# A change to a kernel

A Trainium2 kernel in raw Bass. Each change is traced through the code before it is run; then its result is given, and at the end why.

## The inputs

From the reference program:

~~~python
D_MODEL = 1024
BATCH = 1
SEQ = 512
DEPTH = 2
BRANCH_WIDTH = 512
N_BRANCHES = 3
SWA_Q_HEADS = 8
SWA_KV_HEADS = 2
SWA_GROUP = SWA_Q_HEADS // SWA_KV_HEADS
SWA_HEAD_DIM = BRANCH_WIDTH // SWA_Q_HEADS
WINDOW = 128
N_BUCKETS = 32
MAX_DISTANCE = 128
CONV_CHANNELS = BRANCH_WIDTH
CONV_WIDTH = 31
MLA_HEADS = 8
MLA_Q_RANK = 256
MLA_KV_RANK = 128
MLA_NOPE_DIM = 64
MLA_ROPE_DIM = 32
MLA_V_DIM = BRANCH_WIDTH // MLA_HEADS
ROPE_THETA = 10000.0
Q_BLOCK = 128
D_FF = 4 * D_MODEL
EPS = 1e-6
NEG_INF = -1e30
IN_SPLIT_SIZES = (
    SWA_Q_HEADS * SWA_HEAD_DIM,
    SWA_KV_HEADS * SWA_HEAD_DIM,
    SWA_KV_HEADS * SWA_HEAD_DIM,
    2 * CONV_CHANNELS,
    MLA_Q_RANK,
    MLA_KV_RANK,
    MLA_ROPE_DIM,
    N_BRANCHES * D_MODEL,
)
IN_COLS = sum(IN_SPLIT_SIZES)
IN_SPLIT_POINTS = tuple(sum(IN_SPLIT_SIZES[: i + 1]) for i in range(len(IN_SPLIT_SIZES) - 1))
GRID_W = 64
CTX_LEN = 256
F32 = jnp.float32
A_HEADS = 4
A_QK_DIM = 64
A_V_DIM = 2 * A_QK_DIM
def setup_inputs(seed=0):
    out = dict(first_inputs(seed))
    for name, value in second_inputs(seed + 1).items():
        if name != "x":
            out[name + "_2"] = value
    return out
def setup_inputs(seed=0):
    import zlib
    import numpy as np
    out = dict(_drawn_inputs(seed))
    spreads = {}
    factors = {'swa_sinks': 8.0,
     'g_q_norm': 8.0,
     'g_kv_norm': 5.289,
     'b_dw': 2.92,
     'b_conv_ln': 5.789,
     'l0_norm1_2': 4.492,
     'l0_lam_q1_2': 5.845,
     'l0_lam_k1_2': 3.059,
     'l0_lam_q2_2': 8.0,
     'l0_lam_k2_2': 8.0,
     'l0_subln_2': 5.529,
     'l0_w2_f_2': 8.0,
     'l0_w2_b_2': 8.0,
     'l0_a0_2': 8.0,
     'l0_lnx_w_2': 8.0,
     'l0_lnx_b_2': 30.43,
     'l1_norm1_2': 2.926,
     'l1_norm2_2': 3.063,
     'l1_conv_b_2': 28.349,
     'l1_a_log_f_2': 3.648,
     'l1_d_skip_2': 64.0,
     'l1_ssm_norm_2': 25.604,
     'l1_gk_b_f_2': 8.0,
     'l1_gk_b_b_2': 8.0,
     'l1_gla_norm_2': 8.0,
     'l0_norm2_2': 4.138}
    for name, (base, spread) in spreads.items():
        noise = np.random.default_rng([zlib.crc32(name.encode()), seed]).standard_normal(out[name].shape)
        drawn = base * np.exp(spread * noise) if base else spread * noise
        out[name] = __import__('jax').numpy.asarray(drawn.astype(out[name].dtype))
    for name, factor in factors.items():
        out[name] = (out[name] * factor).astype(out[name].dtype)
    return out
~~~

## The kernel

This version passes the check below. Parts that the changes do not touch are left out, as marked.

~~~python
import math
from contextlib import ExitStack
import numpy as np
import concourse.bass as bass
from concourse import mybir
F32 = mybir.dt.float32
F32R = mybir.dt.float32r
I32 = mybir.dt.int32
ALU = mybir.AluOpType
ACT = mybir.ActivationFunctionType
AX = mybir.AxisListType.X
P = 128
BANK = 512
D_MODEL, SEQ, CTX, DEPTH, D_FF = 1024, 512, 256, 2, 4096
# ... lines 15 to 18 left out
def _const_table():
    parts, at, col = [], {}, 0
# ... lines 21 to 26 left out
        at[name] = (col, a.shape[1])
# ... lines 28 to 38 left out
        for to in (64, 96):
# ... lines 40 to 55 left out
    row, to = i[:, None] % 64, np.arange(64)[None, :]
# ... lines 57 to 60 left out
    for l in range(6):
        b = 1 << l
        pair = row // (2 * b) == to // (2 * b)
        lower, upper = pair & (row // b > to // b), pair & (row // b < to // b)
# ... lines 65 to 87 left out
        self.cleared = None
# ... lines 89 to 99 left out
        self.block = self.cm.__enter__()
        closing = self.closing
        @self.block.gpsimd
        def _(pool):
            for _, handle in closing:
                pool.sem_clear(handle)
# ... lines 106 to 108 left out
        for cm, _ in self.closing:
# ... lines 110 to 129 left out
        at = -(-self.nc.sbuf_base // 32) * 32
# ... lines 131 to 137 left out
        at, width = CONST_AT[name]
# ... lines 139 to 152 left out
class Split:
# ... lines 154 to 180 left out
    def load(self, sp, pair, source):
        sp.dma_start(self.raw[:, pair % 2], source).then_inc(self.landed[pair % 2], 16)
# ... lines 183 to 219 left out
def gemm(kit, name, weights, n_cols, rhs, tokens, evacuate, engine="scalar", following=None, settle=None, **places):
# ... lines 221 to 229 left out
    with Split(kit, name, tokens, **places) as split:
        summed = ph.sem(f"{name}_summed")
        emptied = ph.sem(f"{name}_emptied")
        with ph as block:
            @block.sync
            def _(sp):
                if split.fetch is None:
                    split.load(sp, 0, weights[:, :, 0:256])
                    split.load(sp, 1, weights[:, :, 256:512])
                def turn(i, pairs):
                    for s in range(pairs):
                        sp.wait_ge(split.w_ready, i * 4 + (2 * s - 2))
                        split.load(sp, s, weights[:, :, bass.ds(i * 512 + s * 256, 256)])
                full = n // 4
                if full > 1:
                    with sp.Fori(1, full) as i:
# ... lines 246 to 251 left out
            def _(pe):
# ... lines 253 to 261 left out
                if full > 1:
                    with pe.Fori(1, full) as i:
# ... lines 264 to 269 left out
            def _(act):
# ... lines 271 to 280 left out
                with act.Fori(0, turns) as i:
# ... lines 282 to 284 left out
            def _(dve):
# ... lines 286 to 297 left out
                with dve.Fori(0, turns) as i:
# ... lines 299 to 317 left out
            def _(sp):
                early(sp)
        if store is not None:
            @block.sync
            def _(sp):
                for j in range(tiles):
                    sp.wait_ge(scaled, j + 1)
                    sp.dma_start(store[:, j, :], out[:, j, :]).then_inc(ended, 16)
                sp.wait_ge(ended, 16 * tiles)
        @block.scalar
        def _(act):
            for j in range(tiles):
                act.activation(squares[:, j, 0:tokens], x[:, j, 0:tokens], ACT.Square).then_inc(squared, 1)
            act.activation(kit.stat[:, 63:64], kit.const("ones")[:, 0:1], ACT.Sqrt)
            act.wait_ge(stepped, 1)
            act.activation(stat, stat, ACT.Sqrt).then_inc(rooted, 1)
            if shift:
                for n, (t0, w) in enumerate(spans):
                    for j in range(tiles):
                        act.wait_ge(scaled, n * tiles + j + 1)
                        act.activation(out[:, j, t0:t0 + w], out[:, j, t0:t0 + w], ACT.Identity,
                                       bias=shift(j, n)).then_inc(ended, 1)
# ... lines 340 to 393 left out
def attention(kit, name, units, p_buf, pt_buf, small, beside=()):
# ... lines 395 to 416 left out
    with ph as block:
# ... lines 418 to 453 left out
        def _(dve):
# ... lines 455 to 473 left out
            for u in range(n + 2):
                works = beside[u * len(beside) // n:(u + 1) * len(beside) // n]
# ... lines 476 to 513 left out
            def _(sp):
                early(sp)
        @block.tensor
        def _(pe):
            for b in range(blocks):
                if b >= 8:
                    pe.wait_ge(taken, b - 7)
                for c in range(4):
                    mm = pe.transpose(ps[:, b % 8, c * P:(c + 1) * P], y_tok[:, b, c * P:(c + 1) * P],
                                      kit.const("ident"))
                mm.then_inc(turned, 1)
        @block.vector
        def _(dve):
            for b in range(blocks):
                dve.wait_ge(turned, b + 1)
                src, dst = ps[:, b % 8, :].rearrange("p (c n) -> p c n", c=4), out[:, 0:4, b * P:(b + 1) * P]
                if place:
                    for c in range(4):
                        op = place(dve, c, src[:, c, :], dst[:, c, :], b)
                elif gain is not None:
                    op = dve.tensor_scalar(dst, src, gain, None, ALU.mult)
                else:
                    op = dve.tensor_copy(dst, src)
                op.then_inc(taken, 1)
# ... lines 538 to 547 left out
def opening(kit, d, x2, pack_sb, cols, cvec, cos_sin, bias_dram):
# ... lines 549 to 554 left out
    with ExitStack() as ctx:
# ... lines 556 to 573 left out
        with ph as block:
# ... lines 575 to 596 left out
            def _(pool):
                pool.memset(masked[:, :], MASKED).then_inc(blank, 1)
                pool.memset(cvec[:, :, :], 0.0).then_inc(zeroed, 1)
# ... lines 600 to 616 left out
            def _(pe):
                pe.wait_ge(cut, 2)
                for c in range(chunks):
                    if c % 8 == 0:
                        pe.wait_ge(compared, c // 8 + 1)
                    if c >= 8:
                        pe.wait_ge(taken, c - 7)
                    x = reached[:, c // 8 % 2, c % 8 * BANK:(c % 8 + 1) * BANK]
                    pe.matmul(ps[:, c % 8, :], spread_hi[:, :], x, start=True, stop=False)
                    pe.matmul(ps[:, c % 8, :], spread_lo[:, :], x, start=False, stop=True).then_inc(made, 1)
            @block.vector
            def _(dve):
# ... lines 629 to 659 left out
                freq, quarter, lead = (kit.const("mla_freq", rows)[:, n:n + 1] for n in range(3))
# ... lines 661 to 663 left out
                chain(dve.tensor_scalar(turns[rows, :], angle[rows, :], 1.0 / (2 * math.pi), quarter,
# ... lines 665 to 673 left out
class Gates:
# ... lines 675 to 688 left out
    def load(self, sp, n):
        if n >= GATE_TILES:
            return
        at = AT_CKV + n * P if n < 2 else AT_GATES + (n - 2) * P
        if n >= 2:
            sp.wait_ge(self.ready, n - 1)
        sp.dma_start(self.raw[:, n % 2], self.w_in[:, :, at:at + P]).then_inc(self.landed[n % 2], 16)
# ... lines 696 to 702 left out
    def first(self, sp):
        self.load(sp, 0)
        self.load(sp, 1)
# ... lines 706 to 750 left out
    def sp(self, sp, halves):
        for n in self.finished(halves):
            self.load(sp, n + 4)
# ... lines 754 to 772 left out
def grouped_attention(kit, name, groups, gates, plan, taps, taps_per_group, y, opening=None, beside=None,
# ... lines 774 to 784 left out
        at = u % 2 * 24 + 4 * k
# ... lines 786 to 789 left out
    with ph as block:
# ... lines 791 to 793 left out
        def _(sp):
            for u in range(n + 1):
                gates.sp(sp, plan[u][0])
                gates.sp(sp, plan[u][1])
                if beside:
                    beside.sync(sp, u, adjusted)
            if closing:
                closing(sp)
        @block.tensor
        def _(pe):
            for u in range(n + 1):
# ... lines 805 to 821 left out
                if beside:
                    beside.tensor(pe, u)
# ... lines 824 to 832 left out
                if u >= 1 and u - 1 in lasts:
                    b = lasts.index(u - 1)
# ... lines 835 to 842 left out
        def _(act):
            for u in range(n + 1):
# ... lines 845 to 857 left out
                if beside:
                    beside.scalar(act, u)
# ... lines 860 to 869 left out
                if u >= 1 and u - 1 in lasts:
                    b = lasts.index(u - 1)
# ... lines 872 to 876 left out
        def _(dve):
            chain = Chain(dve, stepped)
            for u in range(n + 1):
# ... lines 880 to 908 left out
                if beside:
                    beside.vector(dve, u)
# ... lines 911 to 947 left out
def window_attention(kit, proj, pack, gates, taps, plan, load_bias, biased, bias, side, u, kpe, cos_sin, y):
# ... lines 949 to 954 left out
    beside = WindowBeside(kit, gates, load_bias, kpe, cos_sin, latent_keys, gated)
    def opening(block):
        @block.sync
        def _(sp):
            gates.load(sp, 2)
            gates.load(sp, 3)
            gates.sp(sp, (0, 1))
        @block.gpsimd
        def _(pool):
            for kb in keys:
                pool.memset(kb[:, 0:P], 0.0)
            pool.memset(values[:, 0, :], 0.0)
            pool.memset(kpe, 0.0)
            pool.memset(u[:, :, 0:TAPS - 1], 0.0).then_inc(padded, 1)
            pool.wait_ge(padded, 1)
            pool.wait_ge(beside.placed, 1)
            for hd in range(1, MLA_HEADS):
                pool.tensor_copy(latent_keys[64:P, hd, :], latent_keys[64:P, 0, :])
        @block.tensor
        def _(pe):
            for b in range(BLOCKS):
                mm = pe.transpose(ps[:, 7, b * P:(b + 1) * P], proj[:, N_V, b * P:(b + 1) * P], kit.const("ident"))
            mm.then_inc(turned, 1)
            gates.multiply(pe, (0, 1))
            pe.wait_ge(padded, 1)
            pe.wait_ge(swapped, 1)
            pe.wait_ge(valued, 2)
        @block.scalar
        def _(act):
            gates.round(act, 0)
            act.activation(keys[1][0:64, P:], proj[64:128, N_K, :], ACT.Copy)
            act.activation(keys[1][64:128, P:], proj[0:64, N_K, :], ACT.Copy).then_inc(swapped, 1)
            gates.round(act, 1)
            for c in range(4):
                act.activation(proj[:, N_U + 4 + c, :], proj[:, N_U + 4 + c, :], ACT.Sigmoid).then_inc(bent, 1)
            gates.act(act, (0, 1))
            act.wait_ge(padded, 1)
# ... lines 992 to 1029 left out
    grouped_attention(kit, "window", groups, gates, plan, taps, 8, y, opening, beside)
# ... lines 1031 to 1041 left out
            def _(sp):
                following(sp)
            @block.scalar
            def _(act):
                for c in range(4):
                    act.wait_ge(centred, c + 1)
                    act.activation(sq[:, c, :], y[:, c, :], ACT.Square).then_inc(squared, 1)
                act.activation(kit.stat[:, 63:64], kit.const("ones")[:, 0:1], ACT.Sqrt)
                act.wait_ge(stepped, 1)
                act.activation(stat, stat, ACT.Sqrt).then_inc(rooted, 1)
                act.activation(kit.stat[:, 62:63], kit.const("ones")[:, 0:1], ACT.Sigmoid)
                for c in range(4):
                    act.wait_ge(normed, c + 1)
                    act.activation(sq[:, c, :], y[:, c, :], ACT.Sigmoid, bias=pack("b_ln", c)).then_inc(bent, 1)
# ... lines 1056 to 1122 left out
        def _(pool):
            pool.wait_ge(q_landed, 96)
            turned = w_q.rearrange("p k h n -> p (k h) n")[:, :, 96:112]
            pool.tensor_scalar(turned, turned, -1.0, None, ALU.mult).then_inc(negated, 1)
# ... lines 1127 to 1245 left out
class MergeLoads:
# ... lines 1247 to 1254 left out
    def weights(self, sp, pair):
        s, t = pair // 4, pair % 4
        sp.dma_start(self.raw[:, pair % 2], self.w_branch[:, 4 * s:4 * s + 4, t * 256:(t + 1) * 256])\
            .then_inc(self.landed[pair % 2], 16)
# ... lines 1259 to 1279 left out
        def _(sp):
            sp.wait_ge(w_ready, 2)
            loads.weights(sp, 2)
            for n in range(3, MERGE_UNITS):
                sp.wait_ge(bent, n - 2)
                loads.logit(sp, n)
                if n % 2 == 0 and n // 2 + 1 < MERGE_UNITS // 2:
                    sp.wait_ge(w_ready, n)
                    loads.weights(sp, n // 2 + 1)
            following(sp)
# ... lines 1290 to 1366 left out
def first_block(kit, x, d, bias_dram, logits, cos_sin, pack2_sb, cvec, mods):
    nc, ph = kit.nc, kit.ph
    with ExitStack() as ctx:
# ... lines 1370 to 1380 left out
        with nc.Fori(0, DEPTH) as layer:
# ... lines 1382 to 1384 left out
                def _(sp):
                    sp.dma_start(pack_sb[:, :], d["pack1"][bass.ds(layer, 1)].rearrange("a p n -> (a p) n"))\
                        .then_inc(loaded, 16)
                    sp.wait_ge(loaded, 16)
# ... lines 1389 to 1406 left out
                    staged = mb("gates_staged", [P, 3, SEQ], F32, attending)
                    side = mb("window_side", [P, 1920], F32, attending)
                    bias = mb("window_bias", [P, 2, SWA_HEADS, 2 * P], F32, attending)
                    flat = proj[:, :, :].rearrange("p k n -> p (k n)")
                    gates = Gates(kit, w_in, (h_hi, h_lo), staged, logits, ys[2][:, 3, :], ys[2][:, 2, :])
                    taps = Taps(kit, pack, u, ys[1])
                    biased, bias_held = zip(*(ph.held_sem(f"bias_landed{s}") for s in range(2)))
                    def load_bias(sp, b):
                        sp.dma_start(bias[:, b % 2, :, :], bias_dram[b].rearrange("h q k -> q h k"))\
                            .then_inc(biased[b % 2], 16)
                    def following(sp):
                        gates.first(sp)
                        load_bias(sp, 0)
                        load_bias(sp, 1)
                    gemm(kit, "project", w_in, 2048, h, SEQ,
                         lambda act, j, banks: act.activation(flat[:, bass.ds(j * SEQ, SEQ)], banks[0], ACT.Copy),
                         fetch=fetch, in_place=h_hi, low_place=h_lo, following=following)
                    ph.live.extend(bias_held)
                    window_attention(kit, proj, pack, gates, taps, window_plan, load_bias, biased, bias, side, u,
                                     ys[2][:, 2, :], cos_sin, ys[0])
                    queries = bias[:, :, :, :].rearrange("p a h n -> p (a h n)").rearrange("p (h n) -> p h n", n=SEQ)
                    latent_prepare(kit, proj, pack, gates, taps, w_q_up, w_kv_up, cos_sin, ys[2], queries)
                    ph.live.append(taps.held)
                    latent_attention(kit, proj, gates, taps, latent_plan, queries, ys[2])
                with ExitStack() as merging:
                    merged = mb("merged", [P, KD, SEQ], F32, merging)
                    with ExitStack() as weighing:
                        slots = mb("gate_logits", [P, 3, SEQ], F32, weighing)
                        bent = mb("gate", [P, 3, SEQ], F32, weighing)
                        product = mb("gated", [P, 2, SEQ], F32, weighing)
                        ys_lo = [mb(f"merge_y_lo{n}", [P, 4, SEQ], F32R, weighing) for n in range(3)]
                        loads = MergeLoads(kit, gates, w_branch, logits)
                        loads.place(slots)
                        fetch = first_weights(kit, "mix_out", w_out)
                        ph.live.extend(gates.held)
                        conv_finish(kit, pack, ys[1], loads)
                        ph.live.extend(loads.held)
                        merge_branches(kit, ys, ys_hi, ys_lo, loads, merged, bent, product, fetch)
                    def add_to_x(dve, j, banks):
                        at = x[:, bass.ds(j, 1), :].rearrange("p a n -> p (a n)")
                        return dve.tensor_tensor(at, at, banks[0], ALU.add)
                    gemm(kit, "mix_out", w_out, D_MODEL, merged[:, :, :], SEQ, add_to_x, engine="vector", fetch=fetch)
            fetch = first_weights(kit, "mlp", w_up)
            norm(kit, "mlp_norm", x, KD, SEQ, lambda j, n: pack("g_mlp", j), h, early=fetch)
            with ExitStack() as modulating:
                at = PACK2_AT["mod_b0"]
                biases = pack2_sb[:, at:at + 96].rearrange("p (a n) -> p a n", a=2)[:, bass.ds(layer, 1), :]
                own = mods[:, bass.ds(layer, 1), :, :].rearrange("p a n e -> p (a n) e")
                modulation = Modulation(kit, modulating, layer_rows(d["mod_w"], layer),
                                        biases.rearrange("p a n -> p (a n)"), cvec, own)
                mlp(kit, "mlp", w_up, w_down, h, SEQ, add_to_x, fetch=fetch, beside=modulation)
                modulation.finish()
            with ph:
                pass
def mlp(kit, name, w_up, w_down, h, tokens, add_to_x, in_place=None, fetch=None, beside=None):
    nc, ph, ps = kit.nc, kit.ph, kit.ps
    quarters, up, tiles = D_FF // 1024, 8, 16
    spans = spans_of(tokens)
    room = 4
    def banks(t):
        b = t % room * len(spans)
        return [ps[:, b + s, 0:w] for s, (_, w) in enumerate(spans)]
    with Split(kit, name, tokens, in_place, fetch=fetch) as split, ExitStack() as ctx:
        def sb(suffix, shape, dtype):
            return ctx.enter_context(nc.sbuf_tensor(f"{name}_{suffix}", shape, dtype))
        hidden_hi, hidden_lo = (sb(n, [P, up, tokens], F32R) for n in ("hidden_hi", "hidden_lo"))
        relu, squares = sb("relu", [P, 2, tokens], F32), sb("squares", [P, tokens], F32)
        summed, relued, squared, rounded, ready, added = (ph.sem(f"{name}_{s}") for s in (
            "summed", "relued", "squared", "hidden_rounded", "hidden_ready", "added"))
        with ph as block:
            @block.sync
            def _(sp):
                def load(q, pair):
                    if pair < 4:
                        split.load(sp, pair, w_up[:, :, bass.ds(q * 1024 + pair * 256, 256)])
                    else:
                        split.load(sp, pair, w_down[:, bass.ds(q * KD, KD), (pair - 4) * 256:(pair - 3) * 256])
                def quarter(q, first):
                    for pair in range(8):
                        if not first or pair >= 2:
# ... lines 1487 to 1494 stand in the diff
                        quarter(q, False)
                else:
                    with sp.Fori(1, quarters) as q:
                        quarter(q, False)
            @block.tensor
            def _(pe):
                def quarter(q, first):
                    for t in range(tiles):
                        if 4 <= t < 12:
                            pe.wait_ge(relued, q * up + (t - 3))
                        elif t >= 12:
                            pe.wait_ge(added, q * up + (t - 11))
                        elif not first:
                            pe.wait_ge(added, q * up + (t - 3))
                        arriving = None
                        if t == 0 and first:
                            arriving = lambda k: pe.wait_ge(split.x_ready, k + 1)
                        if t == up:
                            arriving = lambda k: pe.wait_ge(ready, q * up + (k + 1))
                        x = (split.x_hi, split.x_lo) if t < up else (hidden_hi, hidden_lo)
                        split.multiply(pe, q, t, x, banks(t), spans, tiles, arriving).then_inc(summed, 1)
                        if beside and t in (5, 10, 15):
                            beside.multiply(pe, q, t // 5 - 1)
                quarter(0, True)
                if beside:
                    for q in range(1, quarters):
                        quarter(q, False)
                else:
                    with pe.Fori(1, quarters) as q:
                        quarter(q, False)
            @block.scalar
            def _(act):
                split.round_weights(act, 0, 0, tiles)
                split.round_x(act, h)
                split.round_weights(act, 0, 1, tiles)
                def quarter(q, first, last):
                    for t in range(tiles):
# ... lines 1532 to 1537 stand in the diff
                            for (t0, w), bank in zip(spans, banks(t)):
                                ins = act.activation(relu[:, t % 2, t0:t0 + w], bank, ACT.Relu)
                            ins.then_inc(relued, 1)
# ... lines 1541 to 1548 stand in the diff
                split.rest_of_weights(dve, 0, 0, tiles)
                split.rest_of_x(dve, h)
                split.rest_of_weights(dve, 0, 1, tiles)
                def quarter(q, first, last):
                    for t in range(tiles):
                        if not last or t < tiles - 2:
                            split.rest_of_weights(dve, q, t + 2, tiles)
                        if t < up:
                            if not first or t >= 1:
                                dve.wait_ge(ready, q * up + t)
                            dve.wait_ge(relued, q * up + (t + 1))
                            dve.tensor_tensor(squares[:, :], relu[:, t % 2, :], relu[:, t % 2, :], ALU.mult)\
                                .then_inc(squared, 1)
                            dve.wait_ge(squared, q * up + (t + 1))
                            dve.wait_ge(rounded, q * up + (t + 1))
                            dve.tensor_tensor(hidden_lo[:, t, :], squares[:, :], hidden_hi[:, t, :].bitcast(F32),
                                              ALU.subtract).then_inc(ready, 1)
                        else:
                            if not first:
                                dve.wait_ge(added, q * up + (t - up + 1 - up))
                            dve.wait_ge(summed, q * tiles + (t + 1))
                            add_to_x(dve, t - up, banks(t)).then_inc(added, 1)
                quarter(0, True, False)
                with dve.Fori(1, quarters - 1) as q:
                    quarter(q, False, False)
                quarter(quarters - 1, False, True)
W = CTX + 1 + SEQ
WS = CTX + 2 + SEQ
T2 = CTX + SEQ
EVEN_A, EVEN_B = 1536, 1792
RW_R, RW_K, RW_V, RW_WA, RW_G = 0, 4, 8, 12, 13
DECAY = -math.exp(-0.5)
LAM_INIT = 0.8 - 0.6 * math.exp(0.0)
GN_EPS = 64e-5
PACK2 = [("mod_b0", 48), ("mod_b1", 48), ("n1_0", 8), ("n2_0", 8), ("n1_1", 8), ("n2_1", 8), ("final", 8),
         ("g_final", 8), ("c", 16), ("lam", 4), ("subln", 1), ("mu", 14), ("w0_f", 4), ("w0_b", 4), ("a0", 4),
         ("k_k", 4), ("k_a", 4), ("r_k", 4), ("lnx_w", 4), ("lnx_b", 4), ("conv_w", 40), ("conv_b", 8),
         ("dt_bias", 16), ("a_log", 16), ("d_skip", 4), ("ssm_norm", 4), ("gk_b", 4), ("gla_norm", 1)]
PACK2_AT = {n: sum(w for _, w in PACK2[:i]) for i, (n, _) in enumerate(PACK2)}
PACK2_WIDTH = sum(w for _, w in PACK2)
class Steps:
    def __init__(self, done, *names):
        self.done, self.names, self.i = done, names, None
    def value(self, turn, name):
        return turn * len(self.names) + (self.names.index(name) + 2)
    def before(self, turn):
        return turn * len(self.names) + 1
def over(column_block, n):
    return column_block.unsqueeze(1).broadcast_to([P, n, column_block.shape[-1]])
def along(columns, n):
    return columns.unsqueeze(2).broadcast_to([columns.shape[0], columns.shape[1], n])
class Modulation:
    def __init__(self, kit, ctx, weights, biases, cvec, mods):
        self.kit, self.weights, self.biases, self.cvec, self.mods = kit, weights, biases, cvec, mods
        self.chunks = ctx.enter_context(kit.nc.sbuf_tensor("mod_chunks", [P, 2, 2, 2048], F32))
        self.landed, held = zip(*(kit.ph.held_sem(f"mod_landed{s}") for s in range(2)))
        self.used, more = kit.ph.held_sem("mod_used")
        self.held = held + (more,)
    def load(self, sp, q, i):
        n = 3 * q + i
        if n >= 2:
            sp.wait_ge(self.used, n - 1)
        sp.dma_start(self.chunks[:, n % 2], self.weights[:, 2 * q:2 * q + 2, i * 2048:(i + 1) * 2048])\
            .then_inc(self.landed[n % 2], 16)
    def multiply(self, pe, q, i):
        n = 3 * q + i
        pe.wait_ge(self.landed[n % 2], 16 * (n // 2 + 1))
        for k in range(2):
            for j in range(4):
                mm = pe.matmul(self.kit.ps[32 * j:32 * j + 32, 4 + i, :], self.cvec[:, 2 * q + k, :],
                               self.chunks[:, n % 2, k, j * 512:(j + 1) * 512],
                               start=(q == 0 and k == 0), stop=(q == 3 and k == 1))
        mm.then_inc(self.used, 1)
    def finish(self):
        kit, ph, ps = self.kit, self.kit.ph, self.kit.ps
        ph.live.extend(self.held)
        rows = self.chunks[:, 0].rearrange("p k n -> p (k n)")[:, 0:1536].rearrange("p (i n) -> p i n", i=3)
        taken, turned = ph.sem("mod_taken"), ph.sem("mod_turned")
        with ph as block:
            @block.scalar
            def _(act):
                for i in range(3):
                    act.activation(rows[:, i, :], ps[:, 4 + i, :], ACT.Copy).then_inc(taken, 1)
            @block.tensor
            def _(pe):
                for i in range(3):
                    pe.wait_ge(taken, i + 1)
                    for b in range(4):
                        mm = pe.transpose(ps[:, i, b * P:(b + 1) * P], rows[:, i, b * P:(b + 1) * P], kit.const("ident"))
                    mm.then_inc(turned, 1)
            @block.vector
            def _(dve):
                for i in range(3):
                    dve.wait_ge(turned, i + 1)
                    for n in range(2):
                        src = ps[:, i, :].rearrange("p (b j e) -> p j b e", b=4, j=4)[:, :, :, n]
                        out = self.mods[:, 16 * i:16 * i + 16, n].rearrange("p (j b) -> p j b", j=4)
                        bias = self.biases[:, 16 * i:16 * i + 16].rearrange("p (j b) -> p j b", j=4)
                        dve.tensor_tensor(out, src, bias, ALU.add)
# ... lines 1648 to 1652 left out
        def _(dve):
            for m, (g, at) in enumerate(((g1, 8), (g2, 32))):
                dve.tensor_scalar(gains[:, m, :, :], mods[:, at:at + 8, :], 1.0, None, ALU.add).then_inc(stepped, 1)
                dve.wait_ge(stepped, 2 * m + 1)
                dve.tensor_tensor(gains[:, m, :, :], gains[:, m, :, :], along(g, 2), ALU.mult).then_inc(stepped, 1)
# ... lines 1658 to 1680 left out
            def _(sp):
                sp.dma_start(axial[:, :], axial_dram).then_inc(loaded, 16)
                sp.wait_ge(loaded, 16)
# ... lines 1684 to 1700 left out
            def _(pool):
                pool.wait_ge(loaded, 16)
                for c in range(8):
                    pool.wait_ge(rotated, c + 1)
                    pool.tensor_tensor(proj[:, c, CTX:], proj[:, c, CTX:], cos, ALU.mult).then_inc(cosined, 1)
# ... lines 1706 to 1723 left out
            def _(act):
                act.wait_ge(lam_summed, 1)
                act.activation(lam[:, 2:4], ps[:, 7, 0:2], ACT.Exp).then_inc(lam_exped, 1)
                for b in range(blocks):
                    act.wait_ge(v_turned, b + 1)
                    act.activation(values[:, b, :], ps[:, 4 + b % 3, :], ACT.Copy).then_inc(v_taken, 1)
# ... lines 1730 to 1775 left out
            def _(act):
                for b in range(blocks):
                    act.activation(squares[:, b, :], y_tok[:, b, :], ACT.Square).then_inc(squared, 1)
                act.activation(kit.stat[:, 63:64], kit.const("ones")[:, 0:1], ACT.Sqrt)
                act.wait_ge(normed, 1)
                act.activation(stats, stats, ACT.Sqrt).then_inc(rooted, 1)
# ... lines 1782 to 1793 left out
        at = PACK2_AT[name] + c
# ... lines 1795 to 1800 left out
        def _(sp):
            for m, (w, rows) in enumerate(((w_dram[0], slice(0, 64)), (w_dram[1], slice(0, 64)),
                                           (w_dram[2], slice(64, 128)))):
                sp.dma_start(w2[rows, m, :], w).then_inc(loaded, 16)
            sp.wait_ge(loaded, 48)
# ... lines 1806 to 1886 left out
def rwkv_scan(kit, f, cum, kk, b_neg, y_out, decays, bearer):
# ... lines 1888 to 1908 left out
        t.before = t.decay[:, :, 0:64] if t.fwd else t.decay[:, :, 1:65]
# ... lines 1910 to 1942 left out
        turn(0, 0, before=False)
        for i in range(1, chunks[0]):
            turn(i, 0)
        turn(0, 1, before=(chunks[0] - 1, 0))
# ... lines 1947 to 1956 left out
        n, at = (CTX // 64, 0) if part == 0 else (SEQ // 64, CTX + 1)
        return i * 64 + at if t.fwd else i * -64 + (at + 64 * (n - 1))
    with ph as block:
        @block.tensor
        def _(pe):
# ... lines 1962 to 2011 left out
            for t in dirs:
                pe.wait_ge(zeroed[dirs.index(t)], 1)
# ... lines 2014 to 2100 left out
        at = PACK2_AT[name] + c
# ... lines 2102 to 2112 left out
        def _(sp):
            sp.dma_start(g2, g2_dram).then_inc(loaded, 16)
            following(sp)
            sp.wait_ge(loaded, 16)
# ... lines 2117 to 2164 left out
        def _(act):
            for c in range(4):
                act.wait_ge(subtracted, c + 1)
                act.activation(sq[:, c, :], centred[:, c, :], ACT.Square).then_inc(squared, 1)
            act.activation(kit.stat[:, 63:64], kit.const("ones")[:, 0:1], ACT.Sqrt)
            act.wait_ge(stepped, 1)
            act.activation(stat, stat, ACT.Sqrt).then_inc(rooted, 1)
            act.wait_ge(stepped, 2)
            for c in range(4):
                act.activation(wide[:, c, :].rearrange("p (n e) -> p n e", e=64), along(by_head[:, c, :], 64),
                               ACT.Copy).then_inc(widened, 1)
# ... lines 2176 to 2223 left out
        at = PACK2_AT[name] + c
        return pack2(slice(at, at + 1))
    def cols(name, n, c=0):
        at = PACK2_AT[name] + c
# ... lines 2228 to 2253 left out
                def _(sp):
                    sp.dma_start(w_small[:, :, 0:16], w_in[:, :, AT_DT:AT_GLA]).then_inc(loaded, 16)
                    sp.dma_start(w_small[:, :, 16:32], w_in[:, :, AT_GD:AT_GD + 16]).then_inc(loaded, 16)
                    sp.wait_ge(loaded, 32)
# ... lines 2258 to 2271 left out
                def _(pool):
                    for at in (0, 2 + CTX, width - 2):
                        ins = pool.memset(raw[:, :, at:at + 2], 0.0)
                    ins.then_inc(padded, 1)
# ... lines 2276 to 2453 left out
            def _(sp):
                following(sp)
            @block.vector
            def _(dve):
                for c in range(4):
                    dve.tensor_tensor(y[:, c, 0:SEQ], y[:, c, 0:SEQ], gate[:, c, :], ALU.mult).then_inc(gated, 1)
        norm(kit, "ssm_group", y[:, 0:4, 0:SEQ], 4, SEQ, lambda j, n: col("ssm_norm", j), y[:, 0:4, 0:SEQ],
             squares=ring[:, 0:4 * SEQ].rearrange("p (c n) -> p c n", c=4), group=2)
def first_write(order, c, i, d):
    other = order[1 - d].index(c)
# ... lines 2464 to 2466 left out
def gla_branch(kit, h, gd, pack2, w_in, gk_up, y, fetch, following):
# ... lines 2468 to 2470 left out
        at = PACK2_AT[name] + c
        return pack2(slice(at, at + n))
    with ExitStack() as ctx:
# ... lines 2474 to 2493 left out
            def _(sp):
                for d in range(2):
                    sp.dma_start(up[:, d, :], gk_up[d]).then_inc(loaded, 16)
                sp.wait_ge(loaded, 32)
            @block.tensor
            def _(pe):
                pe.wait_ge(loaded, 32)
                for m in range(4):
                    for n, (t0, w) in enumerate(spans_of(T2)):
                        mm = pe.matmul(ps[:, 2 * m + n, 0:w], up[:, m // 2, (m % 2) * P:(m % 2 + 1) * P],
                                       gd[0:16, t0:t0 + w], start=True, stop=True)
                    mm.then_inc(summed, 1)
            @block.scalar
            def _(act):
                chain = Chain(act, acts)
                for m in range(4):
                    act.wait_ge(summed, m + 1)
                    for n, (t0, w) in enumerate(spans_of(T2)):
                        ins = act.activation(cum[m // 2][:, m % 2, t0:t0 + w], ps[:, 2 * m + n, 0:w], ACT.Identity,
                                             bias=cols("gk_b", 1, m))
                    chain(ins)
                    chain(act.activation(soft[:, m, :], cum[m // 2][:, m % 2, :], ACT.Abs))
                    chain(act.activation(soft[:, m, :], soft[:, m, :], ACT.Exp, scale=-1.0))
                    act.activation(soft[:, m, :], soft[:, m, :], ACT.Ln, bias=1.0).then_inc(softened, 1)
# ... lines 2518 to 2571 left out
        with ph as block:
            @block.tensor
            def _(pe):
# ... lines 2575 to 2607 left out
                for part, n in parts:
                    with pe.Fori(0, n) as i:
# ... lines 2610 to 2614 left out
            def _(act):
                def step(t, turn, at, part, name):
# ... lines 2617 to 2634 left out
                    else:
                        act.wait_ge(t.pe.done, t.pe.value(turn, "out"))
                        out = outs[dirs.index(t)][:, :, bass.ds(at - CTX, 64)]
# ... lines 2638 to 2645 left out
                for part, n in parts:
                    with act.Fori(0, n) as i:
# ... lines 2648 to 2652 left out
            def _(dve):
# ... lines 2654 to 2690 left out
                for part, n in parts:
                    with dve.Fori(0, n) as i:
# ... lines 2693 to 2700 left out
            def _(sp):
                following(sp)
            @block.vector
            def _(dve):
                for c in range(4):
                    dve.tensor_tensor(y[:, 4 + c, 0:SEQ], y[:, 4 + c, 0:SEQ], y_back[:, c, :], ALU.add)
                for c in range(4):
                    dve.wait_ge(bent, c + 1)
                    dve.tensor_tensor(proj[:, GLA_G + c, CTX:], proj[:, GLA_G + c, CTX:], half[:, c, :], ALU.mult)
            @block.scalar
            def _(act):
                for c in range(4):
                    act.activation(half[:, c, :], proj[:, GLA_G + c, CTX:], ACT.Sigmoid).then_inc(bent, 1)
# ... lines 2714 to 2737 left out
        def shift(which, lat_only=False):
# ... lines 2739 to 2761 left out
                    def _(dve):
                        for at in (0, CTX + 1, W + 1):
                            dve.memset(f[:, :, at:at + 1], 0.0)
# ... lines 2765 to 2822 left out
def build(nc, d):
    with ExitStack() as ctx:
# ... lines 2825 to 2835 left out
        with ExitStack() as first:
            cos_sin = first.enter_context(nc.sbuf_tensor("rope_cos_sin", [P, SEQ], F32))
# ... lines 2838 to 2912 left out
~~~

## The check

Each version is built for the chip and then run in the instruction-level simulator with its race detector on. The run must end, and the outputs must be finite and agree with the reference within bounds. A version can fail by a data race, a semaphore race, a deadlock, NaN or inf, wrong values, a read of memory that it has not written, or a refusal by the build. The simulator fills memory that was never written with NaN and refuses most reads of bytes that still belong to an earlier tile. The race detector takes semaphore waits and drains, with what follows from them, as order. Queue order serves between TensorE's matmuls and transposes, except in the row-tile case below; on another engine it does not order a compute instruction's write after an earlier compute instruction's read, whatever the distance. It also counts as data races, when nothing orders them, two engines on one PSUM bank and 32-partition quadrant, reads included; two matmuls from different row tiles of one tiling mode into one bank and quadrant; and two Pool instructions in which different Q7 cores both read or both write the same 16 partitions, the cores being counted from each operand's start partition. A wait on an engine's compute instruction covers its earlier compute instructions. Most reads of SBUF or PSUM bytes last written under another tensor's name are refused, padding included.

## Change 1, to the kernel above

~~~diff
--- before.py
+++ after.py
@@ -1487,8 +1487,6 @@
                             sp.wait_ge(split.w_ready, q * tiles + (2 * pair - 2))
                         if not first or pair >= 2 or split.fetch is None:
                             load(q, pair)
-                        if beside and pair in (1, 3, 5):
-                            beside.load(sp, q, pair // 2)
                 quarter(0, True)
                 if beside:
                     for q in range(1, quarters):
@@ -1532,6 +1530,8 @@
                         act.wait_ge(summed, q * tiles + (t + 1))
                         if not last or t < tiles - 2:
                             split.round_weights(act, q, t + 2, tiles)
+                        if beside and t in (1, 3, 8):
+                            beside.load(act, q, (1, 3, 8).index(t))
                         if t < up:
                             if not first or t >= 2:
                                 act.wait_ge(squared, q * up + (t - 1))
@@ -1541,8 +1541,12 @@
                             act.wait_ge(relued, q * up + (t + 1))
                             act.activation(hidden_hi[:, t, :], relu[:, t % 2, :], ACT.Square).then_inc(rounded, 1)
                 quarter(0, True, False)
-                with act.Fori(1, quarters - 1) as q:
-                    quarter(q, False, False)
+                if beside:
+                    for q in range(1, quarters - 1):
+                        quarter(q, False, False)
+                else:
+                    with act.Fori(1, quarters - 1) as q:
+                        quarter(q, False, False)
                 quarter(quarters - 1, False, True)
             @block.vector
             def _(dve):
~~~

### Trace

1. The hunks, in order.
- Hunk 1 removes from the sync queue `if beside and pair in (1, 3, 5): beside.load(sp, q, pair // 2)`. It touches `mod_chunks`, semaphores `landed[0..1]` and the wait on `used`.
- Hunk 2 adds to the scalar queue `if beside and t in (1, 3, 8): beside.load(act, q, (1, 3, 8).index(t))`, placed after the `summed` wait and after `round_weights`.
- Hunk 3 unrolls the scalar middle quarters in Python when `beside` is set. When it is not, `act.Fori` stays.

2. Are all twelve loads issued, each once? The scalar calls are `quarter(0, True, False)`, then q = 1 and 2 from `range(1, quarters - 1)` with quarters = 4096 // 1024 = 4, then `quarter(3, False, True)`. Each meets t = 1, 3 and 8, and `.index(t)` gives i = 0, 1, 2. So n = 3q + i runs 0..11 in order, matching `beside.multiply(pe, q, t // 5 - 1)` at t = 5, 10, 15. The new load sits outside the `not last` condition, so q = 3 also issues its three.

3. Can the scalar queue block for ever on `self.used`? The wait is `used >= n - 1`, meaning multiplies 0..n-2.
- q = 0: n = 0 and n = 1 have no wait. n = 2 at t = 8 waits for 1. Multiply 0 comes after PE tile 5, and the scalar queue has already passed `summed >= 9`, so PE has finished tile 8, which it issues later. Matmuls complete in program order, as the Trainium skill's TensorE page states, so `used` is already 1.
- q = 1: n = 3 at t = 1 waits for 2, and multiply 1 followed tile 10 of q = 0. n = 4 at t = 3 waits for 3, and multiply 2 followed tile 15 of q = 0. `summed >= 18` and `summed >= 20` are beyond both. n = 5 at t = 8 waits for 4, which is multiply 3 after tile 5 of q = 1.
- q = 3: n = 9, 10, 11 wait for 8, 9, 10, and multiplies 7, 8, 9 precede the tiles already awaited.
The waits on this queue therefore add no new dependency.

4. Can PE wait for a load that the scalar queue reaches only after PE goes on? PE needs chunk 3q after its tile 5, while the load stands at scalar t = 1, needing only PE tile 1. Chunk 3q+1 is needed after tile 10 and loaded at t = 3. Chunk 3q+2 is needed after tile 15 and loaded at t = 8. Between t = 1 and t = 8 the scalar waits are `squared >= q * up + (t - 1)` and `relued`. These concern earlier tiles, and the vector queue's `ready` and `squared` chain does not read `landed` or `used`. No cycle appears.

5. Does a DMA overwrite a slot still being read? Load n writes `self.chunks[:, n % 2]`, last read by multiply n-2. That multiply's final `mm.then_inc(self.used, 1)` takes `used` to n-1, awaited on the issuing queue right before `dma_start`. The same chain orders it after DMA n-2, since multiply n-2 began with its `landed` wait. For n = 11, slot 1 was read by multiply 9, and `used >= 10` covers it.

6. Could increments mix on `landed`? Each slot's semaphore has one DMA in flight: n = 2 starts after multiply 0 has waited for 16, then raises it to 32, which multiply 2 awaits as 16 * (2 // 2 + 1) = 32. The last values are 96 each. PE awaits all of them inside the block, so no DMA outlives it; `finish` then passes the held semaphores to `ph.live`.

7. Is a scalar-queue DMA legal? It moves [128, 2, 2048] FP32 from DRAM to SBUF without a cast, plain HWDGE, which the Trainium skill's DMA page allows from ACT. Two 8 KiB runs per partition are far below the descriptor limit. `self.weights` carries `layer` from `nc.Fori(0, DEPTH)`, an all-engine loop variable also used in vector operands; the body of `layer_rows` is left out.

8. Does the removed block leave sync short of an order? Sync's own loads keep `split.w_ready`, guarding `split.raw`; `used` guarded only the chunks. On the unrolled scalar side, q becomes a plain integer, as quarters 0 and 3 already pass it to `round_weights`. The vector queue's `Fori` issues the same counts as before. PSUM banks do not move: tiles use 0..3, modulation 4..6.

9. Weighing: no ordering fault or cycle was found. The riskiest access is the DMA into `chunks[:, n % 2]` from the scalar queue, closed by `sp.wait_ge(self.used, n - 1)`, which now runs on that queue. What remains is the unseen lowering of the layer offset on ACT. The forecast is a pass.

Verdict before the run: it passes the check (chance of passing: 91 in 100).

### Result

The version passed the check. It also gave the right result on a Trainium2 chip.

## Why change 1 passed

A near version failed with a semaphore race:

~~~text
SemaphoreRace: Pool (I-7912) drains, which waits for semaphore $237 mod_landed0_137 to reach 192, the software DGE's count for the DMAs it queued on it, but the semaphore is at 96 after being decremented or cleared without a dma_reset: on hardware Pool is still waiting (dma_reset the semaphore before clearing it).
~~~

From that version to this one:

~~~diff
--- before.py
+++ after.py
@@ -1495,10 +1495,4 @@
                     with sp.Fori(1, quarters) as q:
                         quarter(q, False)
-            if beside:
-                @block.gpsimd
-                def _(pool):
-                    for q in range(quarters):
-                        for i in range(3):
-                            beside.load(pool, q, i)
             @block.tensor
             def _(pe):
@@ -1537,4 +1531,6 @@
                         if not last or t < tiles - 2:
                             split.round_weights(act, q, t + 2, tiles)
+                        if beside and t in (1, 3, 8):
+                            beside.load(act, q, (1, 3, 8).index(t))
                         if t < up:
                             if not first or t >= 2:
@@ -1546,6 +1542,10 @@
                             act.activation(hidden_hi[:, t, :], relu[:, t % 2, :], ACT.Square).then_inc(rounded, 1)
                 quarter(0, True, False)
-                with act.Fori(1, quarters - 1) as q:
-                    quarter(q, False, False)
+                if beside:
+                    for q in range(1, quarters - 1):
+                        quarter(q, False, False)
+                else:
+                    with act.Fori(1, quarters - 1) as q:
+                        quarter(q, False, False)
                 quarter(quarters - 1, False, True)
             @block.vector
~~~

The easiest place to break is the choice of queue for the `mod_chunks` DMAs. Per layer each `landed` semaphore takes six loads, 6 × 16 = 96, and `DEPTH` is 2. The near version issued them with `beside.load(pool, q, i)`, which is software DGE. Its message says that Pool's drain expected `mod_landed0_137` to reach 192, the count of what was queued, but found 96 after a decrement or clear without a `dma_reset`. 192 is two layers' worth and 96 is one, which fits a clear between layers: `finish` hands these semaphores to `ph.live`, and the printed phase code runs `pool.sem_clear(handle)`; the lines that join the two are left out. The rule is the message's: `dma_reset` a software-DGE semaphore before clearing it, where later software-DGE DMAs are queued on it again, as in the second layer here. Here `beside.load(act, q, (1, 3, 8).index(t))` issues from ACT, which the Trainium skill's DMA page calls HWDGE, so these loads add nothing to that Pool count.

The move to ACT could still deadlock or overwrite a chunk. `sp.wait_ge(self.used, n - 1)` orders load n after multiply n-2, the last reader of its slot. The positions t = 1, 3 and 8 come before PE needs the chunks after tiles 5, 10 and 15, and the `used` values awaited come from multiplies PE has already issued. The Python loop gives `load` the integer q that its `n >= 2` test and tuple index use.

The trace in hindsight. The forecast was right. Steps 3 to 5 decided it: the `used` counts, the absence of a cycle and the slot reuse recount correctly. Step 4 is false in "the scalar waits are `squared >= q * up + (t - 1)` and `relued`. These concern earlier tiles": there is also `summed >= q * tiles + (t + 1)`, and `relued >= q * up + (t + 1)` concerns tile t itself, raised by the ReLU just before it on the same queue. No cycle follows. Step 7 named HWDGE but only as a legality point; no step asked how the semaphores are cleared between layers, where the near version failed. Step 7's open doubt over `layer_rows` on ACT is settled by both the simulator and the chip run. Waits inside `round_weights` rest on left-out lines.

To carry over. When DMA loads inside a layer loop move to another issuing queue, check whether that queue is software DGE and how their semaphores are cleared between layers, as well as the slot-reuse wait and possible cycles on the new queue.
